# A change to a kernel

A Trainium2 kernel in Tile. Each change is traced through the code before it is run; then its result is given, and at the end why.

## The inputs

From the reference program:

~~~python
D_MODEL = 1024
BATCH = 1
SEQ = 1024
DEPTH = 1
DEC_BATCH = 8
DEC_SEQ = 1
PAST_LEN = 4096
PAGE_SIZE = 128
GDN_HEADS = 8
GDN_DK = 128
GDN_DV = 128
GDN_CONV = 4
GDN_CHUNK = 64
GDN_QK = GDN_HEADS * GDN_DK
GDN_V = GDN_HEADS * GDN_DV
GDN_CONV_CH = 2 * GDN_QK + GDN_V
SWA_Q_HEADS = 16
SWA_KV_HEADS = 4
SWA_GROUP = SWA_Q_HEADS // SWA_KV_HEADS
SWA_HD = 64
SWA_Q = SWA_Q_HEADS * SWA_HD
SWA_KV = SWA_KV_HEADS * SWA_HD
WINDOW = 128
D_FF = 2816
FFN_CONV = 3
IN_WIDTHS = (GDN_CONV_CH, GDN_V, GDN_HEADS, GDN_HEADS, SWA_Q, SWA_KV, SWA_KV, D_MODEL, D_MODEL)
IN_WIDTH = GDN_CONV_CH + GDN_V + 2 * GDN_HEADS + SWA_Q + 2 * SWA_KV + 2 * D_MODEL
EPS = 1e-6
kernel_name = "hybrid_gdn_swa_convffn_adaln_step"
_drawn_inputs = setup_inputs
def setup_inputs(seed: int = 0) -> dict:
    key = jax.random.key(seed)
    ks = jax.random.split(key, 32)
    f32 = jnp.float32
    D = D_MODEL
    def nrm(k, shape, s=1.0):
        return jax.random.normal(k, shape, f32) * s
    dt = jnp.exp(jax.random.uniform(ks[12], (DEPTH, GDN_HEADS), f32, math.log(1e-3), math.log(1e-1)))
    return {
        'x_prompt': nrm(ks[0], (BATCH, SEQ, D)),
        'x_sample': nrm(ks[1], (DEC_BATCH, DEC_SEQ, D)),
        'c_prompt': nrm(ks[2], (BATCH, D)),
        'c_sample': nrm(ks[3], (DEC_BATCH, D)),
        'state_gdn_S': nrm(ks[4], (DEPTH, DEC_BATCH, GDN_HEADS, GDN_DK, GDN_DV), 0.1),
        'state_gdn_conv': nrm(ks[5], (DEPTH, DEC_BATCH, GDN_CONV - 1, GDN_CONV_CH)),
        'cache_swa_k': nrm(ks[6], (DEPTH, DEC_BATCH, WINDOW, SWA_KV_HEADS, SWA_HD)),
        'cache_swa_v': nrm(ks[7], (DEPTH, DEC_BATCH, WINDOW, SWA_KV_HEADS, SWA_HD)),
        'state_ffn_conv': nrm(ks[8], (DEPTH, DEC_BATCH, FFN_CONV - 1, D_FF)),
        'w_mod': nrm(ks[9], (DEPTH, D, 6 * D), 0.5 * D ** -0.5),
        'b_mod': nrm(ks[10], (DEPTH, 6 * D), 0.02),
        'norm1_w': 1.0 + nrm(ks[11], (DEPTH, D), 0.05),
        'norm2_w': 1.0 + nrm(ks[13], (DEPTH, D), 0.05),
        'w_in': nrm(ks[14], (DEPTH, D, IN_WIDTH), D ** -0.5),
        'gdn_conv_w': nrm(ks[15], (DEPTH, GDN_CONV, GDN_CONV_CH), GDN_CONV ** -0.5),
        'gdn_a_log': jnp.log(jax.random.uniform(ks[16], (DEPTH, GDN_HEADS), f32, 1.0, 16.0)),
        'gdn_dt_bias': dt + jnp.log(-jnp.expm1(-dt)),
        'gdn_onorm_w': 1.0 + nrm(ks[17], (DEPTH, GDN_DV), 0.05),
        'w_gdn_out': nrm(ks[18], (DEPTH, GDN_V, D), GDN_V ** -0.5),
        'swa_sinks': nrm(ks[19], (DEPTH, SWA_Q_HEADS)),
        'w_swa_out': nrm(ks[20], (DEPTH, SWA_Q, D), SWA_Q ** -0.5),
        'w_o': nrm(ks[21], (DEPTH, D, D), D ** -0.5),
        'w_ffn_gate': nrm(ks[22], (DEPTH, D, D_FF), D ** -0.5),
        'w_ffn_up': nrm(ks[23], (DEPTH, D, D_FF), D ** -0.5),
        'ffn_conv_w': nrm(ks[24], (DEPTH, FFN_CONV, D_FF), FFN_CONV ** -0.5),
        'ffn_conv_b': nrm(ks[25], (DEPTH, D_FF), 0.02),
        'w_ffn_down': nrm(ks[26], (DEPTH, D_FF, D), D_FF ** -0.5),
        'final_norm_w': 1.0 + nrm(ks[27], (D,), 0.05),
    }
def setup_inputs(seed=0):
    import zlib
    import numpy as np
    out = dict(_drawn_inputs(seed))
    spreads = {}
    factors = {'gdn_onorm_w': 8.0, 'swa_sinks': 8.0, 'ffn_conv_b': 8.0}
    for name, (base, spread) in spreads.items():
        noise = np.random.default_rng([zlib.crc32(name.encode()), seed]).standard_normal(out[name].shape)
        drawn = base * np.exp(spread * noise) if base else spread * noise
        out[name] = __import__('jax').numpy.asarray(drawn.astype(out[name].dtype))
    for name, factor in factors.items():
        out[name] = (out[name] * factor).astype(out[name].dtype)
    return out
~~~

## The kernel

This version passes the check below. Parts that the changes do not touch are left out, as marked.

~~~python
from contextlib import ExitStack
import concourse.bass as bass
import concourse.tile as tile
from concourse import mybir
from concourse.masks import make_identity
from concourse._compat import with_exitstack
F32 = mybir.dt.float32
F32R = mybir.dt.float32r
U32 = mybir.dt.uint32
AF = mybir.ActivationFunctionType
ALU = mybir.AluOpType
AX = mybir.AxisListType
PSUM = bass.MemoryType.PSUM
DRAM = bass.MemoryType.DRAM
P = 128
NP = 1024
NS = 8
NT = NP + NS
KC = 8
H = 8
NCH = 8
FT = 22
CONV_W = 3072
EPS = 1e-6
NEG = -1e30
PARTS = [(0, 384), (384, 384), (768, 264)]
COL_GATE, COL_BETA, COL_SQ = 3072, 4096, 4112
COL_SK, COL_SV, COL_GA, COL_GB = 5136, 5392, 5648, 6672
def bc(ap, dim, n):
    a = ap.unsqueeze(dim)
    shape = list(a.shape)
    shape[dim] = n
    return a.broadcast_to(shape)
class Step:
    def __init__(self, ctx, tc, I, O):
        self.ctx, self.tc, self.nc, self.I, self.O = ctx, tc, tc.nc, I, O
        self.cp = self.pool("cp", 1)
        self.dr = self.pool("dr", 1, DRAM)
        self.b1 = self.pool("b1", 1)
        self.wp = self.pool("wp", 2)
        self.pmm = self.pool("pmm", 3, PSUM)
        self.n, self.bufs = 0, {}
        self.lo_engine = None
        self.filler = iter(())
    def pool(self, name, bufs, space=None, ctx=None):
        kw = {} if space is None else {"space": space}
        return (ctx or self.ctx).enter_context(self.tc.tile_pool(name=name, bufs=bufs, **kw))
    def t(self, pool, shape, tag, dt=F32, bufs=None):
        self.n += 1
        bufs = self.bufs.setdefault((id(pool), tag), bufs)
        kw = {} if bufs is None else {"bufs": bufs}
        return pool.tile(shape, dt, tag=tag, name=f"{tag}_{self.n}", **kw)
    def const(self, shape, name, dt=F32):
        return self.cp.tile(shape, dt, tag=name, name=name)
    def constants(self):
# ... lines 56 to 58 left out
        self.ones = self.const([P, P], "ones")
        nc.gpsimd.memset(self.ones, 1.0)
        self.triu = self.const([P, P], "triu")
        nc.gpsimd.affine_select(out=self.triu, in_=self.ones, pattern=[[1, P]], compare_op=ALU.is_ge,
                                fill=0.0, base=0, channel_multiplier=-1)
        self.tril = self.const([P, P], "tril")
        nc.gpsimd.affine_select(out=self.tril, in_=self.ones, pattern=[[-1, P]], compare_op=ALU.is_ge,
                                fill=0.0, base=0, channel_multiplier=1)
        self.trilu = self.const([P, P], "trilu", U32)
        nc.vector.tensor_copy(self.trilu, self.tril)
        self.stril = self.const([P, P], "stril")
        nc.gpsimd.affine_select(out=self.stril, in_=self.ones, pattern=[[-1, P]], compare_op=ALU.is_gt,
                                fill=0.0, base=0, channel_multiplier=1)
        self.mhalf = self.const([P, 1], "mhalf")
        nc.gpsimd.memset(self.mhalf, -0.5)
        self.phalf = self.const([P, 1], "phalf")
        nc.gpsimd.memset(self.phalf, 0.5)
    def power(self, out, in_, expo):
        e = expo[:in_.shape[0], :]
        self.nc.gpsimd.tensor_tensor(out, in_, e.broadcast_to(list(in_.shape)), op=ALU.pow)
    def split(self, hi, lo, x, eng=None):
        self.nc.scalar.activation(hi, x, AF.Copy)
        (eng or self.nc.vector).tensor_tensor(lo, x, hi.bitcast(F32), op=ALU.subtract)
    def load_w(self, src, width=P, pool=None, bufs=None):
        pool = pool or self.wp
        raw = self.t(pool, [P, KC, width], "wraw", bufs=bufs)
        self.nc.sync.dma_start(raw, src.rearrange("(k p) c -> p k c", p=P))
        hi = self.t(pool, [P, KC, width], "whi", F32R, bufs=bufs and 2)
        lo = self.t(pool, [P, KC, width], "wlo", F32R, bufs=bufs and 2)
        self.split(hi, lo, raw, self.lo_engine)
        return hi, lo
    def win(self, col, width=P):
        return self.load_w(self.I["w_in"][0][:, col:col + width], width)
    def project(self, w, X, evac, parts=(0, 1, 2)):
        whi, wlo = w
        for t in parts:
            n = PARTS[t][1]
            ps = self.t(self.pmm, [P, 512], "mm")[:, :n]
            xh, xl = X[t]
            for k in range(KC):
                self.mm3(ps, whi[:, k, :], wlo[:, k, :], xh[:, k, :], xl[:, k, :], k == 0, k == KC - 1)
            evac(t, ps)
    def mm3(self, ps, whi, wlo, xhi, xlo, first, last):
        mm = self.nc.tensor.matmul
        mm(ps, whi, xhi, start=first, stop=False)
        mm(ps, whi, xlo, start=False, stop=False)
        mm(ps, wlo, xhi, start=False, stop=last)
    def new_parts(self):
        return [(self.t(self.b1, [P, KC, n], f"b1h{t}", F32R), self.t(self.b1, [P, KC, n], f"b1l{t}", F32R))
                for t, (_, n) in enumerate(PARTS)]
    def transpose(self, out, in_):
        p = in_.shape[0]
        self.nc.tensor.transpose(out, in_, self.ident[:p, :p])
    def vectors(self, pool, psum):
        nc, I = self.nc, self.I
# ... lines 114 to 123 left out
        ps = self.t(psum, [P, 512], "tr")
# ... lines 125 to 136 left out
    def conditioning(self, pool, psum):
        nc, I = self.nc, self.I
# ... lines 139 to 145 left out
        ps = self.t(psum, [P, KC, 9], "tr")
# ... lines 147 to 155 left out
        self.mT = self.const([P, 48, 9], "mT")
    def modulation(self, pool, psum, rowtag, tag, lo, wpool=None, bufs=None):
        nc = self.nc
        ps = self.t(psum, [18, 4, P], tag)
        for i in range(4):
            hi, lw = self.load_w(self.I["w_mod"][0][:, (lo + i) * P:(lo + i + 1) * P], pool=wpool, bufs=bufs)
            for k in range(KC):
                nc.tensor.matmul(ps[:, i, :], self.c2[:, 0, k, :], hi[:, k, :], start=k == 0, stop=False)
                nc.tensor.matmul(ps[:, i, :], self.c2[:, 1, k, :], lw[:, k, :], start=False, stop=k == KC - 1)
        rows = self.t(pool, [18, 4, P], rowtag)
        nc.vector.tensor_copy(rows, ps)
        ps = self.t(psum, [P, 4, 18], tag)
        for i in range(4):
            self.transpose(ps[:, i, :], rows[:, i, :])
        m = self.mT[:, lo:lo + 4, :]
        nc.vector.tensor_tensor(m, ps[:, :, 0:9], bc(self.bmod[:, lo:lo + 4], 2, 9), op=ALU.add)
        nc.vector.tensor_tensor(m, m, ps[:, :, 9:18], op=ALU.add)
    def norm_scale(self, name, sc, w):
        a = self.const([P, KC, 9], name)
        self.nc.vector.scalar_tensor_tensor(a, self.mT[:, sc:sc + 8, :], 1.0, bc(w, 2, 9), op0=ALU.add, op1=ALU.mult)
        return a
    def token_norm(self, pool, src, p):
        nc = self.nc
        x = self.t(pool, [P, NP], "x", bufs=4)
        nc.sync.dma_start(x[:p, :], src)
        sq = self.t(pool, [P, NP], "sq", bufs=1)
        ss = self.t(pool, [P, 2], "ss", bufs=3)
        nc.scalar.activation(sq[:p, :], x[:p, :], AF.Square, accum_out=ss[:p, 0:1])
        nc.vector.tensor_scalar(ss[:p, 0:1], ss[:p, 0:1], 1.0 / NP, EPS, op0=ALU.mult, op1=ALU.add)
        self.power(ss[:p, 1:2], ss[:p, 0:1], self.mhalf)
        nc.vector.tensor_scalar_mul(x[:p, :], x[:p, :], ss[:p, 1:2])
        return x
    def norm_part(self, pool, psum, t):
        nc, I = self.nc, self.I
        lo, n = PARTS[t]
# ... lines 191 to 215 left out
        nc, I = self.nc, self.I
        whi, wlo = self.win(COL_BETA, 16)
        ch = self.t(pool, [16, NT], "bach")
        for t, (lo, n) in enumerate(PARTS):
# ... lines 220 to 224 left out
        raw = self.t(psum, [P, 9, 16], "tr")
# ... lines 226 to 261 left out
        ps = self.t(psum, [P, 512], "tr")
# ... lines 263 to 267 left out
        ed = self.t(pool, [P, H, NCH], "ed")
# ... lines 269 to 288 left out
    def attention(self, pool, psum):
        nc, I = self.nc, self.I
# ... lines 291 to 297 left out
        V = self.t(pool, [P, NCH, 256], "V", bufs=1)
        for i in range(2):
            w = self.win(COL_SV + i * P)
            vch = self.t(pool, [P, NT], "vch", bufs=1)
            self.project(w, h, lambda t, ps: nc.scalar.copy(vch[:, PARTS[t][0]:PARTS[t][0] + PARTS[t][1]], ps))
            nc.gpsimd.tensor_copy(vx[:, i, :], vch[:, NP:])
            for c0 in (0, 4):
                tp = self.t(psum, [P, 4, P], "pt")
                for c in range(4):
                    self.transpose(tp[:, c, :], vch[:, (c0 + c) * P:(c0 + c + 1) * P])
                nc.vector.tensor_copy(V[:, c0:c0 + 4, i * P:(i + 1) * P], tp)
        nc.sync.dma_start(self.O[8][0, 0].rearrange("w g d -> w (g d)"), V[:, 7, :])
        for i in range(2):
            self.attention_pair(pool, psum, i, V, sink, kx)
        tp = self.t(psum, [P, 2, P], "pt")
        for i in range(2):
            self.transpose(tp[:, i, :], kx[:, i, 0:P])
        ko = self.t(pool, [P, 256], "ko", bufs=1)
        nc.vector.tensor_copy(ko, tp.rearrange("p a b -> p (a b)"))
        nc.sync.dma_start(self.O[6][0, 0].rearrange("w g d -> w (g d)"), ko)
        self.sample_attention(pool, psum, sink, kx, vx)
    def attention_pair(self, pool, psum, i, V, sink, kx):
        nc = self.nc
        h = self.h
        KH = [self.t(pool, [P, NP], "kh", F32R, bufs=2) for _ in range(2)]
        KL = [self.t(pool, [P, NP], "kl", F32R, bufs=2) for _ in range(2)]
        def k_out(t, ps):
            lo, n = PARTS[t]
            np_ = min(n, NP - lo)
            for s in range(2):
                a, b = slice(s * 64, s * 64 + 64), slice(64 - s * 64, 128 - s * 64)
                src = ps[a, :np_]
                hi = KH[s][a, lo:lo + np_]
                nc.scalar.activation(hi, src, AF.Copy)
                nc.scalar.activation(KH[s][b, lo:lo + np_], src, AF.Copy)
                nc.vector.tensor_tensor(KL[s][a, lo:lo + np_], src, hi.bitcast(F32), op=ALU.subtract)
                nc.vector.tensor_tensor(KL[s][b, lo:lo + np_], src, hi.bitcast(F32), op=ALU.subtract)
            if t == 2:
                nc.vector.tensor_copy(kx[:, i, :], ps[:, P:P + 136])
        self.project(self.win(COL_SK + i * P), h, k_out)
        for s in range(2):
            g = 2 * i + s
            Q = []
            for j in range(2):
                qt = 2 * g + j
                Qp = [self.t(pool, [P, NP], "qst", F32R, bufs=4) for _ in range(2)]
                Q += Qp
                def q_out(t, ps, Qp=Qp, qt=qt):
                    lo, n = PARTS[t]
                    np_ = min(n, NP - lo)
                    for r in range(2):
                        a, b = slice(r * 64, r * 64 + 64), slice(64 - r * 64, 128 - r * 64)
                        hi = Qp[r][a, lo:lo + np_]
                        nc.scalar.activation(hi, ps[a, :np_], AF.Copy, scale=0.125)
                        nc.vector.scalar_tensor_tensor(Qp[r][b, lo:lo + np_], ps[a, :np_], 0.125, hi.bitcast(F32),
                                                       op0=ALU.mult, op1=ALU.subtract)
                    if t == 2:
                        nc.vector.tensor_scalar_mul(self.qs[:, qt, :], ps[:, 256:264], 0.125)
                self.project(self.win(COL_SQ + qt * P), h, q_out)
            ob = [self.t(pool, [P, NP], "obt", bufs=3) for _ in range(2)]
            for n in range(NCH):
                self.attention_block(pool, psum, g, n, Q, KH[s], KL[s], V, sink[:, 4 * g:4 * g + 4], ob)
                if n % 2:
                    self.fill()
            for j in range(2):
                nc.sync.dma_start(self.ob[2 * g + j][:, 0:NP], ob[j])
    def attention_block(self, pool, psum, g, n, Q, KH, KL, V, sink, ob):
        nc = self.nc
        E = self.t(pool, [P, 4, P], "E", bufs=3)
        lo = max(0, n - 1) * P
# ... lines 368 to 413 left out
        nc, I = self.nc, self.I
# ... lines 415 to 452 left out
        ps = self.t(psum, [P, P], "ot")
# ... lines 454 to 466 left out
        nc.scalar.activation(pr, ps, AF.Exp, bias=sk[:, 3:4], accum_out=sk[:, 4:5])
# ... lines 468 to 470 left out
        ps = self.t(psum, [P, P], "ot")
# ... lines 472 to 484 left out
    def delta_setup(self):
        nc = self.nc
        self.oa = self.t(self.dr, [8, P, NT], "oa")
        self.zl = self.const([P, 24, 11], "zl")
        self.sgs = self.const([P, H, NS], "sgs")
        self.unit = self.const([P, 8, 32], "unit")
        nc.gpsimd.memset(self.unit, 0.0)
        for g in range(4):
            nc.gpsimd.affine_select(out=self.unit[32 * g:32 * g + 32], in_=self.unit[32 * g:32 * g + 32],
                                    pattern=[[1, 8], [-1, 32]], compare_op=ALU.not_equal, fill=1.0,
                                    base=8 * g, channel_multiplier=0)
# ... lines 496 to 513 left out
    def delta_project(self, pa, pool, h):
        nc = self.nc
        K = self.t(pool, [P, NCH, P], "K", bufs=2)
        Q = self.t(pool, [P, NCH, P], "Q", bufs=2)
        V = self.t(pool, [P, NCH, P], "v0", bufs=1)
        self.conv_tile(pa, 8 + h, K)
        self.conv_tile(pa, h, Q)
        self.conv_tile(pa, 16 + h, V)
        sg = self.t(pool, [P, NT], "sg", bufs=2)
        def gate_out(t, ps):
            lo, n = PARTS[t]
            th = self.t(pa, [P, 512], "th", bufs=2)[:, :n]
            nc.scalar.activation(th, ps, AF.Tanh, scale=0.5)
            nc.vector.scalar_tensor_tensor(sg[:, lo:lo + n], th, 1.0, ps, op0=ALU.add, op1=ALU.mult)
        self.project(self.win(COL_GATE + h * P), self.h, gate_out)
        nc.gpsimd.tensor_copy(self.sgs[:, h, :], sg[:, NP:NT])
        return K, Q, V, sg
    def delta_prepare(self, pool, psum, h, K, Q, V):
        nc = self.nc
        G = self.t(pool, [P, NCH, P], "G", bufs=1)
        rows = self.drow[h * NCH:(h + 1) * NCH]
        nc.sync.dma_start(G, rows[:, 0, :].unsqueeze(0).broadcast_to([P, NCH, P]))
        nc.gpsimd.affine_select(out=G, in_=G, pattern=[[0, NCH], [1, P]], compare_op=ALU.is_ge, fill=NEG,
                                base=0, channel_multiplier=-1)
        nc.vector.tensor_tensor(G, G, bc(self.d[:, h, :], 2, P), op=ALU.subtract)
        nc.scalar.activation(G, G, AF.Exp)
        kd = self.t(pool, [P, NCH, P], "kd", bufs=2)
        n2 = self.t(pool, [P, 2, NCH], "n2", bufs=2)
        for a, src in ((0, K), (1, Q)):
            for c0 in (0, 4):
                tp = self.t(psum, [P, 4, P], "tp", bufs=2)
                for c in range(4):
                    self.transpose(tp[:, c, :], src[:, c0 + c, :])
                junk = self.t(pool, [P, P], "osq", bufs=1)
                for c in range(4):
                    nc.scalar.activation(junk, tp[:, c, :], AF.Square, accum_out=n2[:, a, c0 + c:c0 + c + 1])
                if a == 0:
                    nc.vector.tensor_tensor(kd[:, c0:c0 + 4, :], tp, bc(self.edd[:, h, c0:c0 + 4], 2, P), op=ALU.mult)
        nc.vector.tensor_scalar_add(n2, n2, 4 * EPS)
        nk = self.t(pool, [P, NCH], "nk", bufs=2)
        self.power(nk, n2[:, 0, :], self.phalf)
        nc.vector.tensor_scalar_mul(nk, nk, 0.5)
        c1 = self.t(pool, [P, 2, NCH], "c1", bufs=2)
        nc.vector.reciprocal(c1[:, 1, :], n2[:, 0, :])
        nc.vector.tensor_tensor(c1[:, 0, :], c1[:, 1, :], self.beta[:, h, 0:8], op=ALU.mult)
        nc.vector.tensor_scalar_mul(c1[:, 1, :], c1[:, 0, :], -1.0)
        A = self.t(pool, [P, NCH, P], "A", bufs=2)
        U = G
        for c0 in range(0, NCH, 2):
            kk = self.t(psum, [P, 2, 2, P], "tp", bufs=2)
            for c in range(2):
                nc.tensor.matmul(kk[:, 0, c, :], K[:, c0 + c, :], K[:, c0 + c, :], start=True, stop=True)
                nc.tensor.matmul(kk[:, 1, c, :], K[:, c0 + c, :], Q[:, c0 + c, :], start=True, stop=True)
            nc.vector.tensor_tensor(A[:, c0:c0 + 2, :], kk[:, 1], G[:, c0:c0 + 2, :], op=ALU.mult)
            for c in range(2):
                nc.vector.scalar_tensor_tensor(U[:, c0 + c, :], kk[:, 0, c, :], c1[:, 1, c0 + c:c0 + c + 1],
                                               G[:, c0 + c, :], op0=ALU.mult, op1=ALU.mult)
        vn = self.t(pool, [P, NCH, P], "vn", bufs=2)
        for c0 in (0, 4):
            tp = self.t(psum, [P, 4, P], "tp", bufs=2)
            for c in range(4):
                self.transpose(tp[:, c, :], V[:, c0 + c, :])
            nc.vector.tensor_tensor(vn[:, c0:c0 + 4, :], tp, bc(nk[:, c0:c0 + 4], 2, P), op=ALU.mult)
        for c in (0, 4):
            e = self.t(pool, [P, 4, P], "ed", bufs=1)
            nc.sync.dma_start(e, rows[c:c + 4, 1, :].unsqueeze(0).broadcast_to([P, 4, P]))
            nc.vector.tensor_tensor(Q[:, c:c + 4, :], Q[:, c:c + 4, :], e, op=ALU.mult)
        W = self.unit_inverse(pool, psum, U, self.W[h % 2])
        return Q, kd, A, vn, W, n2, c1
    def delta_scan(self, pool, psum, h, K, sg, Qd, kd, A, vn, W, n2, c1):
        nc = self.nc
        S = None
        so = self.t(pool, [P, NCH], "so", bufs=2)
        f = self.t(pool, [P, NCH], "f", bufs=2)
        for n in range(NCH):
            if n % 4 == 0:
                ops = self.t(psum, [P, 4, P], "o", bufs=1)
            if S is None:
                y = vn[:, n, :]
            else:
                y = self.t(pool, [P, P], "y", bufs=2)
                ks = self.t(psum, [P, P], "rc", bufs=2)
                nc.tensor.matmul(ks, K[:, n, :], S, start=True, stop=True)
                nc.vector.scalar_tensor_tensor(y, ks, self.ned[:, h, n:n + 1], vn[:, n, :], op0=ALU.mult, op1=ALU.add)
            sp = self.t(psum, [P, P], "rc", bufs=2)
            nc.tensor.matmul(sp, W[:, n, :], y, start=True, stop=True)
            s = self.t(pool, [P, P], "s", bufs=2)
            nc.scalar.activation(s, sp, AF.Copy, scale=c1[:, 0, n:n + 1])
            ds = self.t(psum, [P, P], "rc", bufs=2)
            nc.tensor.matmul(ds, kd[:, n, :], s, start=True, stop=True)
            o = ops[:, n % 4, :]
            if S is not None:
                nc.tensor.matmul(o, Qd[:, n, :], S, start=True, stop=False)
            nc.tensor.matmul(o, A[:, n, :], s, start=S is None, stop=True)
            S2 = self.t(pool, [P, P], "S", bufs=2)
            if S is None:
                nc.vector.tensor_copy(S2, ds)
            else:
                nc.vector.scalar_tensor_tensor(S2, S, self.edl[:, h, n:n + 1], ds, op0=ALU.mult, op1=ALU.add)
            S = S2
            if n % 4 == 3:
                c0 = n - 3
                junk = self.t(pool, [P, P], "osq2", bufs=1)
                for c in range(4):
                    nc.scalar.activation(junk, ops[:, c, :], AF.Square, accum_out=so[:, c0 + c:c0 + c + 1])
                nc.vector.tensor_scalar_mul(so[:, c0:c0 + 4], so[:, c0:c0 + 4], 1.0 / P)
                nc.vector.scalar_tensor_tensor(so[:, c0:c0 + 4], n2[:, 1, c0:c0 + 4], EPS * P, so[:, c0:c0 + 4],
                                               op0=ALU.mult, op1=ALU.add)
                self.power(f[:, c0:c0 + 4], so[:, c0:c0 + 4], self.mhalf)
                on = vn[:, c0:c0 + 4, :]
                nc.vector.tensor_tensor(on, ops, bc(f[:, c0:c0 + 4], 2, P), op=ALU.mult)
                tp = self.t(psum, [P, 4, P], "rc", bufs=2)
                for c in range(4):
                    self.transpose(tp[:, c, :], on[:, c, :])
                g = sg[:, c0 * P:(c0 + 4) * P]
                nc.vector.scalar_tensor_tensor(g, tp.rearrange("p c i -> p (c i)"), self.onw, g,
                                               op0=ALU.mult, op1=ALU.mult)
        nc.sync.dma_start(self.O[2][0, 0, h], S)
        nc.sync.dma_start(self.oa[h][:, 0:NP], sg[:, 0:NP])
    def unit_inverse(self, pool, psum, U, W):
        nc = self.nc
        ud = self.t(self.dr, [NCH, 4, 32, 32], "ud", bufs=2)
        for b in range(4):
            r = slice(32 * b, 32 * b + 32)
            nc.sync.dma_start(ud[:, b].rearrange("n j i -> j n i"), U[r, :, r])
        pairs = [(slice(a, a + 32), slice(a + 32, a + 64)) for a in (0, 64)]
        U32 = self.t(pool, [P, NCH, 32], "U32", bufs=1)
        UZ = self.t(pool, [P, NCH, 64], "UZ", bufs=1)
        U64, Zb = UZ[0:64], UZ[64:128]
        for a, b in pairs:
            nc.gpsimd.tensor_copy(U32[a], U[a, :, b])
        nc.gpsimd.tensor_copy(U64, U[0:64, :, 64:128])
        MR = self.t(pool, [P, 32, 32], "MR", bufs=1)
        for g in range(4):
            nc.sync.dma_start(MR[32 * g:32 * g + 32], ud.rearrange("n b j i -> (n b) j i"))
        nc.vector.memset(MR.rearrange("p j i -> p (j i)")[:, ::33], 1.0)
        T = self.t(pool, [P, 8, 32], "T", bufs=1)
        nc.gpsimd.tensor_copy(T, self.unit)
        for i in range(1, 32):
            tmp = self.t(pool, [P, 8, 32], "tmp", bufs=1)
            m = tmp[:, :, 0:i + 1]
            nc.vector.tensor_tensor(m, T[:, :, 0:i + 1], bc(MR[:, 0:i + 1, i], 1, 8), op=ALU.mult)
            nc.vector.tensor_reduce(T[:, :, i], m, axis=AX.X, op=ALU.add)
        wd = self.t(self.dr, [NCH, 4, 32, 32], "wd", bufs=2)
        for g in range(4):
            nc.sync.dma_start(wd[:, :, 8 * g:8 * g + 8, :].rearrange("n b q i -> (n b) q i"), T[32 * g:32 * g + 32])
        W32 = self.t(pool, [P, NCH, 32], "W32", bufs=1)
        for b in range(4):
            nc.sync.dma_start(W32[32 * b:32 * b + 32], wd[:, b].rearrange("n q i -> q n i"))
        TT = self.t(pool, [P, 2, NCH, 32], "TT", bufs=1)
        nc.gpsimd.memset(TT[0:32, 1], 0.0)
        flat = lambda a: a.rearrange("p n i -> p (n i)")
        nc.vector.transpose(flat(TT[:, 0]), flat(W32))
        nc.vector.transpose(flat(TT[32:64, 1]), flat(W32[32:64]))
        for b in range(4):
            r = slice(32 * b, 32 * b + 32)
            nc.scalar.copy(W[r, :, r], W32[r])
        zp = self.t(psum, [P, NCH, 32], "tp", bufs=2)
        Zc = self.t(pool, [P, NCH, 32], "Zc", bufs=1)
        qp = self.t(psum, [P, NCH, 32], "tp", bufs=2)
        for n in range(NCH):
            for a, b in pairs:
                nc.tensor.matmul(zp[b, n, :], U32[a, n, :], TT[a, 0, n, :], start=True, stop=True)
        for a, b in pairs:
            nc.scalar.copy(Zc[b], zp[b])
        for n in range(NCH):
            for a, b in pairs:
                nc.tensor.matmul(qp[a, n, :], Zc[b, n, :], W32[b, n, :], start=True, stop=True)
        w01 = self.t(pool, [32, NCH, 32], "w01", bufs=1)
        nc.scalar.copy(w01, qp[0:32])
        for a, b in pairs:
            nc.scalar.copy(W[a, :, b], qp[a])
        nc.vector.transpose(flat(TT[32:64, 0]), flat(w01))
        zp = self.t(psum, [P, NCH, 2, 32], "tp", bufs=2)
        for n in range(NCH):
            nc.tensor.matmul(zp[64:128, n], U64[:, n, :], TT[0:64, :, n, :], start=True, stop=True)
        nc.scalar.copy(Zb, zp[64:128].rearrange("p n a i -> p n (a i)"))
        qp = self.t(psum, [64, NCH, 64], "tp", bufs=2)
# ... lines 692 to 695 left out
    def sample_delta(self, pa, pool, psum):
        nc, I = self.nc, self.I
        zl, cw = self.zl, self.cw
        room = [self.t(pool, [P, NP], "v0"), self.t(pool, [P, NP], "G")]
        used = [0, 0]
        def small(r, *shape):
            n = 1
            for x in shape:
                n *= x
            v = room[r][:, used[r]:used[r] + n]
            used[r] += n
            letters = "abcd"[:len(shape)]
            return v.rearrange(f"p ({' '.join(letters)}) -> p {' '.join(letters)}", **dict(zip(letters, shape)))
        st = small(0, 24, NS, 3)
        act, tmp = small(0, 24, NS), small(0, 24, NS)
        nc.sync.dma_start(self.O[5][0][:, 0:2, :], I["state_gdn_conv"][0][:, 1:3, :])
        for c0 in range(0, 24, 8):
            rows = self.t(pool, [24, NP], "MR")
            nc.sync.dma_start(rows, I["state_gdn_conv"][0].rearrange("b j c -> (b j) c")[:, c0 * P:(c0 + 8) * P])
            tp = self.t(psum, [P, 8, 24], "tp")
# ... lines 716 to 719 left out
        for j in range(3):
            nc.vector.tensor_tensor(tmp, st[:, :, :, j], bc(cw[:, j, :], 2, NS), op=ALU.mult)
            nc.vector.tensor_tensor(act, act, tmp, op=ALU.add)
        nc.scalar.activation(tmp, act, AF.Tanh, scale=0.5)
        nc.vector.scalar_tensor_tensor(act, tmp, 1.0, act, op0=ALU.add, op1=ALU.mult)
        for c0 in range(0, 24, 4):
            tp = self.t(psum, [11, 4, P], "tp")
            for c in range(4):
                self.transpose(tp[:, c, :], zl[:, c0 + c, :])
            zr = self.t(pool, [11, 4 * P], "TT")
            nc.scalar.copy(zr, tp.rearrange("r c i -> r (c i)"))
            nc.sync.dma_start(self.O[4][0, 0][:, c0 * P:(c0 + 4) * P], zr[0:3, :])
            nc.sync.dma_start(self.O[5][0][:, 2, c0 * P:(c0 + 4) * P], zr[3:11, :])
        flat = lambda a: a.rearrange("p a h b -> p (a h b)")
        f3 = lambda a: a.rearrange("p h b -> p (h b)")
        qk = act[:, 0:16, :].rearrange("p (a h) b -> p a h b", a=2)
        v = act[:, 16:24, :]
        sq = small(1, 2, H, NS)
        nc.vector.tensor_tensor(sq, qk, qk, op=ALU.mult)
        ps = self.t(psum, [P, 1], "rc")
# ... lines 740 to 767 left out
        ps = self.t(psum, [H * NS, P], "rc")
# ... lines 769 to 773 left out
        ps = self.t(psum, [H * NS, 1], "rc")
# ... lines 775 to 779 left out
        for h in range(H):
# ... lines 781 to 783 left out
            nc.sync.dma_start(db, dlr[h].unsqueeze(0).broadcast_to([P, NS, P]))
            nc.gpsimd.tensor_tensor(db, db, bc(kq[:, h, :, 0], 2, P), op=ALU.mult)
            for b in range(NS):
                nc.vector.scalar_tensor_tensor(S0[:, b, :], S0[:, b, :], self.egb[:, b, 0, h:h + 1], db[:, b, :],
                                               op0=ALU.mult, op1=ALU.add)
            nc.sync.dma_start(self.O[3][0][:, h].rearrange("b k v -> k b v"), S0)
    def rows_rsqrt(self, pool, psum, ps, n, scale, eps):
        nc = self.nc
        r = self.t(pool, [P, 2], "rrs", bufs=2)
        nc.vector.tensor_scalar(r[:n, 0:1], ps, scale, eps, op0=ALU.mult, op1=ALU.add)
        self.power(r[:n, 1:2], r[:n, 0:1], self.mhalf)
        dg = self.t(pool, [P, P], "osq")
        nc.vector.tensor_scalar_mul(dg[:n, :n], self.ident[:n, :n], r[:n, 1:2])
        out = self.t(psum, [P, n], "rc")
        nc.tensor.matmul(out, self.ones[:n, :], dg[:n, :n], start=True, stop=True)
        return out
    def load_parts(self, pool, src):
        out = []
        for t, (lo, n) in enumerate(PARTS):
            hi = self.t(pool, [P, KC, n], f"b2h{t}", F32R, bufs=1)
            lw = self.t(pool, [P, KC, n], f"b2l{t}", F32R, bufs=1)
            for k in range(KC):
                r = self.t(pool, [P, 384], "b2r", bufs=3)[:, :n]
                self.nc.sync.dma_start(r, src[k, :, lo:lo + n])
                self.split(hi[:, k, :], lw[:, k, :], r)
            out.append((hi, lw))
        return out
    def sigmoid(self, out, ps, th):
        self.nc.scalar.activation(th, ps, AF.Tanh, scale=0.5)
        self.nc.vector.tensor_scalar(out, th, 0.5, 0.5, op0=ALU.mult, op1=ALU.add)
    def fill(self, n=1):
        self.later(lambda: [next(self.filler, None) for _ in range(n)])
    def later(self, f, by=1000000):
        p = self.tc.cur_priority
        self.tc.cur_priority = p + by
        r = f()
        self.tc.cur_priority -= by
        return r
    def gates(self, pool):
        nc = self.nc
        self.sgb, self.sga = self.t(self.dr, [8, P, NT], "sgb"), self.t(self.dr, [8, P, NT], "sga")
        for col, dst in ((COL_GB, self.sgb), (COL_GA, self.sga)):
            for j in range(8):
                w = self.win(col + j * P)
                def out(t, ps):
                    lo, n = PARTS[t]
                    s = self.t(pool, [P, 384], "gt", bufs=2)[:, :n]
                    nc.scalar.activation(s, ps, AF.Tanh, scale=0.5)
                    nc.gpsimd.tensor_scalar(s, s, 0.5, 0.5, op0=ALU.mult, op1=ALU.add)
                    nc.sync.dma_start(dst[j][:, lo:lo + n], s)
                for t in range(3):
                    self.project(w, self.h, out, parts=(t,))
                    yield
    def branches(self, pool, pool2):
        nc, I = self.nc, self.I
        ub = [self.t(pool, [P, KC, n], f"t{t}", bufs=1) for t, (_, n) in enumerate(PARTS)]
        ob = self.load_parts(pool2, self.ob)
        for j in range(8):
            sb = self.t(pool, [P, NT], "sgx", bufs=1)
            nc.sync.dma_start(sb, self.sgb[j])
            def yb_out(t, ps):
                lo, n = PARTS[t]
                nc.vector.tensor_tensor(ub[t][:, j, :], ps, sb[:, lo:lo + n], op=ALU.mult)
            self.project(self.load_w(I["w_swa_out"][0][:, j * P:(j + 1) * P]), ob, yb_out)
        oa = self.load_parts(pool2, self.oa)
        self.mix = self.new_parts()
        for j in range(8):
            sa = self.t(pool, [P, NT], "sgx", bufs=1)
            nc.sync.dma_start(sa, self.sga[j])
            def ya_out(t, ps):
                lo, n = PARTS[t]
                u, v = ub[t][:, j, :], sa[:, lo:lo + n]
                nc.vector.tensor_tensor(v, ps, v, op=ALU.mult)
                nc.vector.tensor_tensor(u, u, v, op=ALU.add)
                self.split(self.mix[t][0][:, j, :], self.mix[t][1][:, j, :], u)
            self.project(self.load_w(I["w_gdn_out"][0][:, j * P:(j + 1) * P]), oa, ya_out)
    def residual(self, xpool, pool, psum):
        nc, I = self.nc, self.I
        mT, mT2 = self.mT, self.a2
        self.x1 = [self.t(xpool, [P, KC, n], f"x1_{t}", bufs=1) for t, (_, n) in enumerate(PARTS)]
        for t, (lo, n) in enumerate(PARTS):
            for c in range(0, n, P):
                w = min(P, n - c)
                x = self.t(pool, [P, NP], "xr", bufs=2)
                src = I["x_prompt"][0][lo + c:lo + c + P, :] if w == P else I["x_sample"].rearrange("b s d -> (b s) d")
                nc.sync.dma_start(x[:w, :], src)
                for k0 in (0, 4):
                    ps = self.t(psum, [P, 4, P], "xt", bufs=2)
                    for k in range(4):
                        self.transpose(ps[:, k, :w], x[:w, (k0 + k) * P:(k0 + k + 1) * P])
                    nc.scalar.copy(self.x1[t][:, k0:k0 + 4, c:c + w], ps[:, :, :w])
        wo = []
        w_o = lambda j: I["w_o"][0][:, j * P:(j + 1) * P]
        for j in range(6):
            raw = self.t(self.wp, [P, KC, P], "wraw")
            nc.sync.dma_start(raw, w_o(j).rearrange("(k p) c -> p k c", p=P))
            hi = self.t(pool, [P, KC, P], f"woh{j}", F32R, bufs=1)
            lw = self.t(pool, [P, KC, P], f"wol{j}", F32R, bufs=1)
            self.split(hi, lw, raw)
            wo.append((hi, lw))
        self.h2 = []
        for t, (lo, n) in enumerate(PARTS):
            for j in range(8):
                w = wo[j] if j < 6 else self.load_w(w_o(j))
                self.project(w, self.mix, lambda t, ps: self.add_gated(t, ps, j, 16), parts=(t,))
            self.h2.append(self.second_norm(pool, psum, t, n))
    def add_gated(self, t, ps, j, m):
        nc = self.nc
        n = PARTS[t][1]
        np_ = n // P * P
        x = self.x1[t][:, j, :]
        nc.vector.scalar_tensor_tensor(x[:, :np_], ps[:, :np_], self.mT[:, m + j, 8:9], x[:, :np_],
                                       op0=ALU.mult, op1=ALU.add)
        if n % P:
            tmp = self.t(self.cp, [P, NS], "gtmp", bufs=2)
            nc.vector.tensor_tensor(tmp, ps[:, np_:n], self.mT[:, m + j, 0:8], op=ALU.mult)
            nc.vector.tensor_tensor(x[:, np_:n], x[:, np_:n], tmp, op=ALU.add)
    def second_norm(self, pool, psum, t, n):
        nc = self.nc
# ... lines 903 to 922 left out
        hl = self.t(self.b1, [P, KC, n], f"b1l{t}", F32R)
# ... lines 924 to 935 left out
        nc, I = self.nc, self.I
# ... lines 937 to 947 left out
        tmp = self.t(pool, [P, FT, NS], "ftmp", bufs=1)
        nc.vector.tensor_tensor(sp, st[:, :, :, 0], bc(fcw[:, 0, :], 2, NS), op=ALU.mult)
        nc.vector.tensor_tensor(tmp, st[:, :, :, 1], bc(fcw[:, 1, :], 2, NS), op=ALU.mult)
        nc.vector.tensor_tensor(sp, sp, tmp, op=ALU.add)
# ... lines 952 to 955 left out
        for f0 in range(0, FT, group):
# ... lines 957 to 970 left out
    def ffn_tile(self, pool, f, sp):
        nc, I = self.nc, self.I
# ... lines 973 to 979 left out
        col = lambda j: fcw[:, j, f:f + 1]
        nc.vector.tensor_scalar(a[:, :NP], z[:, 2:2 + NP], col(2), col(3), op0=ALU.mult, op1=ALU.add)
        nc.vector.scalar_tensor_tensor(a[:, :NP], z[:, 0:NP], col(0), a[:, :NP], op0=ALU.mult, op1=ALU.add)
        nc.vector.scalar_tensor_tensor(a[:, :NP], z[:, 1:1 + NP], col(1), a[:, :NP], op0=ALU.mult, op1=ALU.add)
        nc.vector.scalar_tensor_tensor(a[:, NP:], z[:, 2 + NP:], col(2), sp[:, f, :], op0=ALU.mult, op1=ALU.add)
        th = self.t(pool, [P, NT], "fth", bufs=1)
        nc.scalar.activation(th, a, AF.Tanh, scale=0.5)
        nc.vector.scalar_tensor_tensor(a, th, 1.0, a, op0=ALU.add, op1=ALU.mult)
        hi = self.t(pool, [P, NT], "fhi", F32R, bufs=3)
        lo = self.t(pool, [P, NT], "flo", F32R, bufs=3)
        def up(t, ps):
            c, n = PARTS[t]
            s = slice(c, c + n)
            nc.vector.scalar_tensor_tensor(a[:, s], ps, 0.5, a[:, s], op0=ALU.mult, op1=ALU.mult)
            self.split(hi[:, s], lo[:, s], a[:, s])
        self.project(self.load_w(I["w_ffn_up"][0][:, f * P:(f + 1) * P]), self.h2, up)
        return hi, lo
    def ffn_down(self, pool, f0, acts, last=False):
        nc, I = self.nc, self.I
        ws = []
        for i in range(len(acts)):
            raw = self.t(self.wp, [P, NP], "wraw")
            nc.sync.dma_start(raw, I["w_ffn_down"][0][(f0 + i) * P:(f0 + i + 1) * P, :])
            hi = self.t(pool, [P, NP], "wdh", F32R, bufs=2)
            lo = self.t(pool, [P, NP], "wdl", F32R, bufs=2)
            self.split(hi, lo, raw)
            ws.append((hi, lo))
        order = [(j, t) for t in range(3) for j in range(8)] if last else [(j, t) for j in range(8) for t in range(3)]
        for j, t in order:
            c, n = PARTS[t]
            ps = self.t(self.pmm, [P, 512], "mm")[:, :n]
            for i, ((wh, wl), (ah, al)) in enumerate(zip(ws, acts)):
                self.mm3(ps, wh[:, j * P:(j + 1) * P], wl[:, j * P:(j + 1) * P], ah[:, c:c + n], al[:, c:c + n],
                         i == 0, i == len(acts) - 1)
            self.add_gated(t, ps, j, 40)
    def last_norm(self, pool, psum):
        nc, I = self.nc, self.I
        fw = self.t(pool, [P, NP], "fw", bufs=1)
        nc.sync.dma_start(fw, I["final_norm_w"].unsqueeze(0).broadcast_to([P, NP]))
        for t, (lo, n) in enumerate(PARTS):
# ... lines 1020 to 1040 left out
    def run(self):
# ... lines 1042 to 1058 left out
        with S() as ca:
            pg, pa = self.pool("pg", 1, ctx=ca), self.pool("pa", 1, ctx=ca)
            self.filler = self.gates(pg)
            with S() as c:
                pool, psum = self.pool("p2", 1, ctx=c), self.pool("q2", 1, PSUM, ctx=c)
                self.attention(pool, psum)
            with S() as c:
                pool, psum = self.pool("p4", 1, ctx=c), self.pool("q4", 1, PSUM, ctx=c)
                self.W = [self.t(pool, [P, NCH, P], f"W{i}", bufs=1) for i in range(2)]
                for w in self.W:
                    nc.gpsimd.memset(w, 0.0)
                K, Q, V, sg = self.delta_project(pa, pool, 0)
                for h in range(H):
                    r = self.delta_prepare(pool, psum, h, K, Q, V)
                    nxt = self.later(lambda: self.delta_project(pa, pool, h + 1), 5000) if h + 1 < H else None
                    self.fill(3)
                    self.later(lambda: self.modulation(pg, self.pmm, "mrow", "mm", 16 + 4 * h))
                    self.delta_scan(pool, psum, h, K, sg, *r)
                    if nxt:
                        K, Q, V, sg = nxt
                self.sample_delta(pa, pool, psum)
                self.fill(100)
                self.a2 = self.norm_scale("a2", 32, self.n2w)
        with S() as c:
            pool, pool2 = self.pool("p6", 1, ctx=c), self.pool("p6b", 1, ctx=c)
            self.branches(pool, pool2)
        with S() as c:
            xpool = self.pool("px", 1, ctx=c)
            with S() as c2:
                pool, psum = self.pool("p7", 1, ctx=c2), self.pool("q7", 1, PSUM, ctx=c2)
                self.residual(xpool, pool, psum)
            with S() as c2:
                pool, psum = self.pool("p8", 1, ctx=c2), self.pool("q8", 1, PSUM, ctx=c2)
                self.feed_forward(pool, psum)
            with S() as c2:
                pool, psum = self.pool("p9", 1, ctx=c2), self.pool("q9", 1, PSUM, ctx=c2)
                self.last_norm(pool, psum)
@with_exitstack
def body(ctx, tc, I, O):
    Step(ctx, tc, I, O).run()
_INS = ['x_prompt', 'x_sample', 'c_prompt', 'c_sample', 'state_gdn_S', 'state_gdn_conv', 'cache_swa_k',
# ... lines 1100 to 1102 left out
_OUTS = [((1, 1024, 1024), 'float32'), ((8, 1, 1024), 'float32'),
# ... lines 1104 to 1108 left out
def kernel(**inputs):
# ... lines 1110 to 1116 left out
    for name in _INS:
        a = _np.ascontiguousarray(inputs[name])
        arrays[f"in_{name}_dram"] = a
        ins[name] = nc.dram_tensor(f"in_{name}_dram", a.shape, _mybir.dt.from_np(a.dtype), kind="ExternalInput").ap()
    for i, (shape, dtype) in enumerate(_OUTS):
        dt = _mybir.dt.from_np(_np.dtype(dtype))
        outs.append(nc.dram_tensor(f"out_{i}_dram", shape, dt, kind="ExternalOutput").ap())
# ... lines 1124 to 1128 left out
~~~

## The check

Each version is built for the chip and then run in the instruction-level simulator with its race detector on. The run must end, and the outputs must be finite and agree with the reference within bounds. A version can fail by a data race, a semaphore race, a deadlock, NaN or inf, wrong values, a read of memory that it has not written, or a refusal by the build. The simulator fills memory that was never written with NaN and refuses most reads of bytes that still belong to an earlier tile. Tile gives a tile its slot at its first write; tiles of one tag take their slots in the order in which the code first writes them, while other ready work may be reordered; a deadlock over slots is found when the kernel is built.

## Change 1, to the kernel above

~~~diff
--- before.py
+++ after.py
@@ -38,7 +38,8 @@
         self.dr = self.pool("dr", 1, DRAM)
         self.b1 = self.pool("b1", 1)
         self.wp = self.pool("wp", 2)
-        self.pmm = self.pool("pmm", 3, PSUM)
+        self.pmm = self.pool("pmm", 2, PSUM)
+        self.pmf = self.pool("pmf", 1, PSUM)
         self.n, self.bufs = 0, {}
         self.lo_engine = None
         self.filler = iter(())
@@ -79,21 +80,21 @@
     def split(self, hi, lo, x, eng=None):
         self.nc.scalar.activation(hi, x, AF.Copy)
         (eng or self.nc.vector).tensor_tensor(lo, x, hi.bitcast(F32), op=ALU.subtract)
-    def load_w(self, src, width=P, pool=None, bufs=None):
-        pool = pool or self.wp
-        raw = self.t(pool, [P, KC, width], "wraw", bufs=bufs)
-        self.nc.sync.dma_start(raw, src.rearrange("(k p) c -> p k c", p=P))
-        hi = self.t(pool, [P, KC, width], "whi", F32R, bufs=bufs and 2)
-        lo = self.t(pool, [P, KC, width], "wlo", F32R, bufs=bufs and 2)
+    def load_split(self, pool, shape, src, tag, bufs=None):
+        raw = self.t(pool, shape, "raw", bufs=1)
+        self.nc.sync.dma_start(raw, src)
+        hi, lo = (self.t(pool, shape, tag + x, F32R, bufs=bufs) for x in "hl")
         self.split(hi, lo, raw, self.lo_engine)
         return hi, lo
-    def win(self, col, width=P):
-        return self.load_w(self.I["w_in"][0][:, col:col + width], width)
-    def project(self, w, X, evac, parts=(0, 1, 2)):
+    def load_w(self, src, width=P, pool=None, bufs=None):
+        return self.load_split(pool or self.wp, [P, KC, width], src.rearrange("(k p) c -> p k c", p=P), "w", bufs)
+    def win(self, col, width=P, pool=None, bufs=None):
+        return self.load_w(self.I["w_in"][0][:, col:col + width], width, pool, bufs)
+    def project(self, w, X, evac, parts=(0, 1, 2), psum=None):
         whi, wlo = w
         for t in parts:
             n = PARTS[t][1]
-            ps = self.t(self.pmm, [P, 512], "mm")[:, :n]
+            ps = self.t(psum or self.pmm, [P, 512], "mm")[:, :n]
             xh, xl = X[t]
             for k in range(KC):
                 self.mm3(ps, whi[:, k, :], wlo[:, k, :], xh[:, k, :], xl[:, k, :], k == 0, k == KC - 1)
@@ -309,6 +310,7 @@
         nc.sync.dma_start(self.O[8][0, 0].rearrange("w g d -> w (g d)"), V[:, 7, :])
         for i in range(2):
             self.attention_pair(pool, psum, i, V, sink, kx)
+        self.fill(2)
         tp = self.t(psum, [P, 2, P], "pt")
         for i in range(2):
             self.transpose(tp[:, i, :], kx[:, i, 0:P])
@@ -657,11 +659,11 @@
         wd = self.t(self.dr, [NCH, 4, 32, 32], "wd", bufs=2)
         for g in range(4):
             nc.sync.dma_start(wd[:, :, 8 * g:8 * g + 8, :].rearrange("n b q i -> (n b) q i"), T[32 * g:32 * g + 32])
-        W32 = self.t(pool, [P, NCH, 32], "W32", bufs=1)
+        W32 = self.t(pool, [P, NCH, 32], "T", bufs=1)
         for b in range(4):
             nc.sync.dma_start(W32[32 * b:32 * b + 32], wd[:, b].rearrange("n q i -> q n i"))
-        TT = self.t(pool, [P, 2, NCH, 32], "TT", bufs=1)
-        nc.gpsimd.memset(TT[0:32, 1], 0.0)
+        TT = self.t(pool, [P, 2, NCH, 32], "MR", bufs=1)
+        nc.vector.memset(TT[0:32, 1], 0.0)
         flat = lambda a: a.rearrange("p n i -> p (n i)")
         nc.vector.transpose(flat(TT[:, 0]), flat(W32))
         nc.vector.transpose(flat(TT[32:64, 1]), flat(W32[32:64]))
@@ -669,7 +671,7 @@
             r = slice(32 * b, 32 * b + 32)
             nc.scalar.copy(W[r, :, r], W32[r])
         zp = self.t(psum, [P, NCH, 32], "tp", bufs=2)
-        Zc = self.t(pool, [P, NCH, 32], "Zc", bufs=1)
+        Zc = self.t(pool, [P, NCH, 32], "tmp", bufs=1)
         qp = self.t(psum, [P, NCH, 32], "tp", bufs=2)
         for n in range(NCH):
             for a, b in pairs:
@@ -726,7 +728,7 @@
             tp = self.t(psum, [11, 4, P], "tp")
             for c in range(4):
                 self.transpose(tp[:, c, :], zl[:, c0 + c, :])
-            zr = self.t(pool, [11, 4 * P], "TT")
+            zr = self.t(pool, [11, 4 * P], "UZ")
             nc.scalar.copy(zr, tp.rearrange("r c i -> r (c i)"))
             nc.sync.dma_start(self.O[4][0, 0][:, c0 * P:(c0 + 4) * P], zr[0:3, :])
             nc.sync.dma_start(self.O[5][0][:, 2, c0 * P:(c0 + 4) * P], zr[3:11, :])
@@ -802,10 +804,10 @@
         for t, (lo, n) in enumerate(PARTS):
             hi = self.t(pool, [P, KC, n], f"b2h{t}", F32R, bufs=1)
             lw = self.t(pool, [P, KC, n], f"b2l{t}", F32R, bufs=1)
-            for k in range(KC):
-                r = self.t(pool, [P, 384], "b2r", bufs=3)[:, :n]
-                self.nc.sync.dma_start(r, src[k, :, lo:lo + n])
-                self.split(hi[:, k, :], lw[:, k, :], r)
+            for k in range(0, KC, 2):
+                raw = self.t(pool, [P, 2, 384], "b2r", bufs=2)[:, :, :n]
+                self.nc.sync.dma_start(raw, src[k:k + 2, :, lo:lo + n].rearrange("k p n -> p k n"))
+                self.split(hi[:, k:k + 2], lw[:, k:k + 2], raw)
             out.append((hi, lw))
         return out
     def sigmoid(self, out, ps, th):
@@ -824,7 +826,7 @@
         self.sgb, self.sga = self.t(self.dr, [8, P, NT], "sgb"), self.t(self.dr, [8, P, NT], "sga")
         for col, dst in ((COL_GB, self.sgb), (COL_GA, self.sga)):
             for j in range(8):
-                w = self.win(col + j * P)
+                w = self.win(col + j * P, pool=pool, bufs=1)
                 def out(t, ps):
                     lo, n = PARTS[t]
                     s = self.t(pool, [P, 384], "gt", bufs=2)[:, :n]
@@ -832,7 +834,7 @@
                     nc.gpsimd.tensor_scalar(s, s, 0.5, 0.5, op0=ALU.mult, op1=ALU.add)
                     nc.sync.dma_start(dst[j][:, lo:lo + n], s)
                 for t in range(3):
-                    self.project(w, self.h, out, parts=(t,))
+                    self.project(w, self.h, out, (t,), self.pmf)
                     yield
     def branches(self, pool, pool2):
         nc, I = self.nc, self.I
@@ -875,12 +877,7 @@
         wo = []
         w_o = lambda j: I["w_o"][0][:, j * P:(j + 1) * P]
         for j in range(6):
-            raw = self.t(self.wp, [P, KC, P], "wraw")
-            nc.sync.dma_start(raw, w_o(j).rearrange("(k p) c -> p k c", p=P))
-            hi = self.t(pool, [P, KC, P], f"woh{j}", F32R, bufs=1)
-            lw = self.t(pool, [P, KC, P], f"wol{j}", F32R, bufs=1)
-            self.split(hi, lw, raw)
-            wo.append((hi, lw))
+            wo.append(self.load_split(pool, [P, KC, P], w_o(j).rearrange("(k p) c -> p k c", p=P), f"wo{j}", 1))
         self.h2 = []
         for t, (lo, n) in enumerate(PARTS):
             for j in range(8):
@@ -998,12 +995,7 @@
         nc, I = self.nc, self.I
         ws = []
         for i in range(len(acts)):
-            raw = self.t(self.wp, [P, NP], "wraw")
-            nc.sync.dma_start(raw, I["w_ffn_down"][0][(f0 + i) * P:(f0 + i + 1) * P, :])
-            hi = self.t(pool, [P, NP], "wdh", F32R, bufs=2)
-            lo = self.t(pool, [P, NP], "wdl", F32R, bufs=2)
-            self.split(hi, lo, raw)
-            ws.append((hi, lo))
+            ws.append(self.load_split(pool, [P, NP], I["w_ffn_down"][0][(f0 + i) * P:(f0 + i + 1) * P, :], "wd", 2))
         order = [(j, t) for t in range(3) for j in range(8)] if last else [(j, t) for j in range(8) for t in range(3)]
         for j, t in order:
             c, n = PARTS[t]
@@ -1072,7 +1064,7 @@
                     r = self.delta_prepare(pool, psum, h, K, Q, V)
                     nxt = self.later(lambda: self.delta_project(pa, pool, h + 1), 5000) if h + 1 < H else None
                     self.fill(3)
-                    self.later(lambda: self.modulation(pg, self.pmm, "mrow", "mm", 16 + 4 * h))
+                    self.later(lambda: self.modulation(pg, self.pmf, "raw", "mm", 16 + 4 * h, pg, 1))
                     self.delta_scan(pool, psum, h, K, sg, *r)
                     if nxt:
                         K, Q, V, sg = nxt
~~~

### Trace

1. The hunks in order.
- `pmm` goes from 3 banks to 2; a new `pmf` PSUM pool has 1.
- `load_split` is new: tag `raw` with bufs=1, `hi`/`lo` under `tag+"h"`/`tag+"l"`. `load_w` uses it (`wh`, `wl`); `win` and `project` take pools.
- `attention`: an added `self.fill(2)` after the pairs.
- `unit_inverse`: `W32` moves to tag `T`, `TT` to `MR`, `Zc` to `tmp`; the memset of `TT` moves from gpsimd to vector.
- `sample_delta`: `zr` moves from tag `TT` to `UZ`.
- `load_parts`: pairs of k, `b2r` [P,2,384] bufs=2.
- `gates`: weights in `pg` with bufs=1, PSUM `pmf`.
- `residual`, `ffn_down`: `load_split` in their own pools.
- `run`: `modulation` with PSUM `pmf`, rows in tag `raw`, weights in `pg` with bufs=1.

2. PSUM count. The passing code has 3 `mm` banks; now 2+1=3. In the delta phase `tp` 2, `o` 1 and `rc` 2 give 5, total 8 of 8 banks. Unchanged, so it closes.

3. Sharing in `pg`. Both `gates` and `modulation` take `raw`, `wh` and `wl` at one slot each, and one `mm` slot in `pmf`. `gates` loads `w` once and uses it over three steps: `for t in range(3): ... yield`. Can `modulation` be issued while a gate weight still has later uses? If so, its `wh` would wait for a projection whose `pmf` tile comes after modulation's own `mm` tile: a slot cycle. The count decides. In `attention_pair`, `if n % 2: self.fill()` fires at n=1,3,5,7, so 4 per s, 8 per i, 16 for both i. The added `fill(2)` makes 18 = 6 weights of 3 steps. The eighteenth `next` stops after t=2 of the sixth weight, whose tiles have no later reader.

4. Continuing through the heads. At h=0, `fill(3)` takes steps 19 to 21, one whole weight; then modulation runs with lo=16. At h=3, steps 28 to 30; at h=7, steps 40 to 42, then lo=44. `fill(100)` takes 43 to 48, the last of 2·8·3=48. Every modulation thus falls on a weight boundary. Without the two added steps the boundary would be off by two; with them the cycle is absent. Lines of `attention_block` and `conv_tile` are left out, and a further `fill` there is not assumed.

5. One modulation with single slots. i=0: `raw` by DMA, split to `wh`/`wl`, 16 matmuls into `ps[:, 0, :]`. i=1: `raw` is free after the split of i=0, `wh` after its matmuls. i=3 is the same. Then `rows`, [18,4,128] at 2048 B in the 4096 B `raw` slot, waits only for the split of i=3. The second `ps` waits for the copy to `rows`, which has no later dependency on it. Its transposes read `rows`, then vector adds evacuate it. Nothing waits on something issued later.

6. Accumulation in the `pmf` bank. The four groups use disjoint 128-column spans and each starts with `start=k == 0`. The Trainium skill's PSUM page says a start clears bits of the whole bank and quadrant, which damages a group still open. Here group i ends at k=7 before group i+1 begins, so finished data stays. Gate projections use the same bank only through the single slot. Closed.

7. `wp` with one `raw`. The two readers of `raw` are the `AF.Copy` activation and the subtract, both in `split`; each next DMA waits for them. `wh`/`wl` pass bufs=None, giving the pool's 2. A width-16 load shares the tag at the larger size. Each `w` is consumed in its own `project` call.

8. `W32` in tag `T`. Is `T` still needed when `W32` lands? The last readers of `T` are the four DMAs into `wd`; the `W32` DMAs read `wd` and so follow them anyway. All four 32-partition blocks of `W32` are written. `T` of the next head follows the last reader of `W32`.

9. `TT` in tag `MR`: 2 KiB inside 4 KiB. The last `MR` reader is the multiply at i=31. `TT[:, 0]` is fully written, `TT[0:32, 1]` by memset, `TT[32:64, 1]` by a transpose; the wide matmul reads `TT[0:64]`. Vector memset on SBUF is legal. No unwritten byte is read in the printed lines.

10. `Zc` in tag `tmp`: both are 1024 B. It follows 31 `tmp` tiles, whose last reader is the final reduce. Copies write `Zc[b]` for 32:64 and 96:128, exactly the blocks the matmuls read. The four lines after are left out, but the slot's next owner is in the next head.

11. `zr` in `UZ`: 512 floats are 2048 B, and `UZ` is 8·64·4=2048 B. Six trips, each after the two DMAs of the one before. All 11 rows are written by the copy before rows 0:3 and 3:11 leave.

12. `load_parts`: the source `src[k:k+2, :, lo:lo+n]` becomes [P,2,n], matching `raw`. Trips k=0,2,4,6 cover all 8. At t=2, n=264, the sliced tile has row step 384 and the split reads only the written 264. Destination `hi[:, k:k+2]` is [P,2,264]. Partition stays in dim 0 on the SBUF side.

13. `residual` and `ffn_down`. Tags `wo0h` to `wo5l` have one slot each and live through the loop, as before; `wdh`/`wdl` keep 2. The split's low part may now go to `lo_engine`; all operands are in SBUF. Whether left-out code uses tag `raw` in those pools is not shown.

14. Space. `pg` was `gt` 3072 + `mrow` 2048 = 5120 B; now `gt` 3072 + 3·4096 = 15360 B, so +10240. `wp` loses 4096. Delta's pool loses 1024+2048+1024 = 4096, net +2048 there; in attention net +6144. `p6b` gains 1536 and `p7`, `p8` gain 4096, offset by `wp`. Totals cannot be formed, because many tiles are in left-out lines, as are callers passing larger `bufs` to early `modulation`.

15. Weighing. The riskiest new access is the shared single `wh`/`wl`/`pmf` slot between the paused generator and `modulation`; `self.fill(2)`, making 16 into 18, closes it. The slot reuse in `unit_inverse` follows data order. What remains open is the SBUF fit, with a growth of about 6 KiB during attention. The forecast is a pass.

Verdict before the run: it passes the check (chance of passing: 83 in 100).

### Result

The version passed the check.

## Why change 1 passed

A near version deadlocked:

~~~text
DeadlockException: Deadlock detected!
Tile z_987_6456 (needed by I-6457, InstMemset from kernel.py::499) is waiting for a slot of tag 'z' of pool 'pa' (bufs=2); all of that tag's slots are held by z_971_6264, z_979_6360.
Tile wl_989_6459 (needed by I-6460, InstDMACopy from kernel.py::85) is waiting for a slot of tag 'wl' of pool 'wp' (bufs=2); all of that tag's slots are held by wl_973_6267, wl_981_6363.
Tile wl_837_5724 (needed by I-5725, InstDMACopy from kernel.py::85) is waiting for a slot of tag 'wl' of pool 'pg' (bufs=1); all of that tag's slots are held by wl_832_5689.
[cut]
~~~

From that version to this one (the hunks that bear on the fault; 5 others are left out):

~~~diff
--- before.py
+++ after.py
@@ -39,5 +39,6 @@
         self.b1 = self.pool("b1", 1)
         self.wp = self.pool("wp", 2)
-        self.pmm = self.pool("pmm", 3, PSUM)
+        self.pmm = self.pool("pmm", 2, PSUM)
+        self.pmf = self.pool("pmf", 1, PSUM)
         self.n, self.bufs = 0, {}
         self.lo_engine = None
@@ -90,9 +91,9 @@
     def win(self, col, width=P, pool=None, bufs=None):
         return self.load_w(self.I["w_in"][0][:, col:col + width], width, pool, bufs)
-    def project(self, w, X, evac, parts=(0, 1, 2)):
+    def project(self, w, X, evac, parts=(0, 1, 2), psum=None):
         whi, wlo = w
         for t in parts:
             n = PARTS[t][1]
-            ps = self.t(self.pmm, [P, 512], "mm")[:, :n]
+            ps = self.t(psum or self.pmm, [P, 512], "mm")[:, :n]
             xh, xl = X[t]
             for k in range(KC):
@@ -310,4 +311,5 @@
         for i in range(2):
             self.attention_pair(pool, psum, i, V, sink, kx)
+        self.fill(2)
         tp = self.t(psum, [P, 2, P], "pt")
         for i in range(2):
@@ -834,5 +835,5 @@
                     nc.sync.dma_start(dst[j][:, lo:lo + n], s)
                 for t in range(3):
-                    self.project(w, self.h, out, parts=(t,))
+                    self.project(w, self.h, out, (t,), self.pmf)
                     yield
     def branches(self, pool, pool2):
@@ -1064,5 +1065,5 @@
                     nxt = self.later(lambda: self.delta_project(pa, pool, h + 1), 5000) if h + 1 < H else None
                     self.fill(3)
-                    self.later(lambda: self.modulation(pg, self.pmm, "mrow", "mm", 16 + 4 * h, pg, 1))
+                    self.later(lambda: self.modulation(pg, self.pmf, "raw", "mm", 16 + 4 * h, pg, 1))
                     self.delta_scan(pool, psum, h, K, sg, *r)
                     if nxt:
~~~

The rule comes from the code and the message. `gates` writes each single-slot weight (`pool=pool, bufs=1`) once and reads it over three yields. Head 0's `modulation` wants the same `pg` slots, and tiles of one tag are first written in code order.

The near version had no `self.fill(2)`. Attention pulls 16 steps, so `self.fill(3)` ends at step 19, t=0 of the seventh weight. The remaining reads come only at the next head, and their `mm` tiles come after modulation's `mm` tile, which cannot be written until modulation has that weight's slot.

The message shows it: `wl_837` of `pg` waits on `wl_832`. The names fit: weight 831/832, `mm` 833, `gt` 834, then modulation's `ps` 835, weight 836/837. The pairing is likely, as the message names no owners. The jammed `mm` tag, shared there with every projection, likely stalled `z` and the `wp` weights.

With `fill(2)`, attention pulls 18 steps and each `fill(3)` ends on a weight boundary. `pmf` only separates filler banks from the main projections; within `pmf` an off-boundary weight would still cycle (not run).

The earlier kernel also stopped mid-weight, but both used `wp` with two slots per tag, which likely left modulation one.

On a chip. No chip run of this version is shown, and a pass in the simulator leaves that open.

The trace in hindsight. No step that the verdict rests on is false. The last sentence of step 7 is too wide: the width-16 load is unpacked into `whi, wlo` ahead of a loop over `PARTS` whose body is left out, so no `project` call is shown for it. Steps 3 and 4 decided it: 16 plus 2 is 18, six weights of three, and heads end at 21, 30 for h=3 and 42 for h=7, with `fill(100)` taking 43 to 48. Those counts recompute. Step 3 foresaw the near version's cycle, including the ordering of the `mm` tiles. Step 4 rested on no further `fill` in left-out `attention_block` and `conv_tile`; the near message's tile names agree for the steps around modulation. Step 14 left the SBUF total open and step 13 the use of tag `raw` in left-out code; the build and pass settle both for this version. Steps 9 and 10 also rested partly on left-out lines of `unit_inverse`, which the simulator pass covers. The byte counts recompute.

To carry over. When a paused generator and another routine share a single-slot tag, count the generator's steps at every point where the other routine is issued, and check that no tile of the generator still has readers to come whose own tiles are ordered behind it.
